# A change to a kernel

A Trainium2 kernel in Tile. Each change is traced through the code before it is run; then its result is given, and at the end why.

## The inputs

From the reference program:

~~~python
D_MODEL = 1024
BATCH = 1
SEQ = 256
DEPTH = 2
CHUNK = 64
RET_HEADS = 4
RET_QK_DIM = 256
RET_V_DIM = 512
RET_QK_W = RET_HEADS * RET_QK_DIM
RET_V_W = RET_HEADS * RET_V_DIM
ROPE_THETA = 10000.0
CONV_CH = D_MODEL
CONV_WIDTH = 31
MEM_LEN = 256
X_HEADS = 4
X_HEAD_DIM = D_MODEL // X_HEADS
FFN_DIM = 2816
FFN_CONV_WIDTH = 3
IN_SPLITS = (RET_QK_W, RET_QK_W, RET_V_W, RET_V_W, 2 * CONV_CH, 2 * D_MODEL)
IN_W = sum(IN_SPLITS)
RMS_EPS = 1e-6
LN_EPS = 1e-5
kernel_name = "hybrid_retention_conformer_stream_block"
_drawn_inputs = setup_inputs
def setup_inputs(seed: int = 0) -> dict:
    key = jax.random.key(seed)
    ks = iter(jax.random.split(key, 32))
    f32 = jnp.float32
    L, D = DEPTH, D_MODEL
    def w(shape, fan_in):
        return jax.random.normal(next(ks), shape, f32) * (fan_in ** -0.5)
    def gain(shape):
        return 1.0 + 0.02 * jax.random.normal(next(ks), shape, f32)
    def bias(shape):
        return 0.02 * jax.random.normal(next(ks), shape, f32)
    x = jax.random.normal(next(ks), (BATCH, SEQ, D), f32)
    mem = jax.random.normal(next(ks), (BATCH, MEM_LEN, D), f32)
    positions = jnp.broadcast_to(jnp.arange(SEQ, dtype=jnp.int32)[None, :], (BATCH, SEQ))
    return {
        "x": x,
        "mem": mem,
        "positions": positions,
        "norm_mix_g": gain((L, D)),
        "w_in": w((L, D, IN_W), D),
        "b_gate": bias((L, 2 * D)),
        "ret_gn_g": gain((L, RET_V_W)),
        "w_ret_out": w((L, RET_V_W, D), RET_V_W),
        "conv_dw_w": w((L, CONV_WIDTH, CONV_CH), CONV_WIDTH),
        "conv_dw_b": bias((L, CONV_CH)),
        "conv_ln_g": gain((L, CONV_CH)),
        "conv_ln_b": bias((L, CONV_CH)),
        "w_conv_out": w((L, CONV_CH, D), CONV_CH),
        "b_conv_out": bias((L, D)),
        "w_mix_out": w((L, D, D), D),
        "norm_xattn_g": gain((L, D)),
        "norm_mem_g": gain((L, D)),
        "w_xq": w((L, D, D), D),
        "w_xkv": w((L, D, 2 * D), D),
        "w_xo": w((L, D, D), D),
        "norm_ffn_g": gain((L, D)),
        "w_up": w((L, D, 2 * FFN_DIM), D),
        "ffn_dw_w": w((L, FFN_CONV_WIDTH, FFN_DIM), FFN_CONV_WIDTH),
        "ffn_dw_b": bias((L, FFN_DIM)),
        "w_down": w((L, FFN_DIM, D), FFN_DIM),
        "norm_final_g": gain((D,)),
    }
def setup_inputs(seed=0):
    import zlib
    import numpy as np
    out = dict(_drawn_inputs(seed))
    spreads = {}
    factors = {'b_gate': 8.0,
     'ret_gn_g': 5.891,
     'conv_dw_b': 2.724,
     'conv_ln_g': 4.966,
     'conv_ln_b': 5.858,
     'b_conv_out': 3.632,
     'norm_xattn_g': 8.0,
     'norm_mem_g': 8.0,
     'norm_ffn_g': 2.809,
     'ffn_dw_b': 4.129,
     'norm_final_g': 2.85}
    for name, (base, spread) in spreads.items():
        noise = np.random.default_rng([zlib.crc32(name.encode()), seed]).standard_normal(out[name].shape)
        drawn = base * np.exp(spread * noise) if base else spread * noise
        out[name] = __import__('jax').numpy.asarray(drawn.astype(out[name].dtype))
    for name, factor in factors.items():
        out[name] = (out[name] * factor).astype(out[name].dtype)
    return out
~~~

## The kernel

This version passes the check below.

~~~python
from contextlib import ExitStack
import concourse.bass as bass
import concourse.tile as tile
from concourse import mybir
from concourse._compat import with_exitstack
F32 = mybir.dt.float32
F32R = mybir.dt.float32r
I32 = mybir.dt.int32
AF = mybir.ActivationFunctionType
ALU = mybir.AluOpType
P = 128
D = 1024
KT = 8
N = 256
DEPTH = 2
HEADS = 4
TAPS = 31
FFN = 2816
FT = 22
CHUNK = 64
RMS_EPS = 1e-6
LN_EPS = 1e-5
MAGIC = 12582912.0
COLS = {}
_at = 0
for _n, _w in (("norm_mix_g", 8), ("b_gate", 16), ("ret_gn_g", 16), ("conv_dw_w", 8 * TAPS),
               ("conv_dw_b", 8), ("conv_ln_g", 8), ("conv_ln_b", 8), ("b_conv_out", 8),
               ("norm_xattn_g", 8), ("norm_mem_g", 8), ("norm_ffn_g", 8),
               ("ffn_dw_w", FT * 3), ("ffn_dw_b", FT)):
    COLS[_n] = (_at, _w)
    _at += _w
LAYER_COLS = _at
N_COLS = DEPTH * LAYER_COLS + 8
Q0, K0, V0, G0, C0, S0 = 0, 4, 8, 16, 24, 32
RAWS = 4
UNITS = 4
BLOCKS = 5
BANKS = 7
TEMPS = 8
ROT_BY = 20
CONV_END = 1
MEM_AT = 6
def by_token(x):
    return x.rearrange("p k n -> p (k n)").rearrange("p (t d) -> p t d", t=2)
class Split(tuple):
    def __new__(cls, tile):
        self = super().__new__(cls, (tile[:, :, 0, :], tile[:, :, 1, :]))
        self.tile = tile
        return self
def urgent(fn):
    def wrapped(self, *args, **kwargs):
        with self.tc.high_priority():
            return fn(self, *args, **kwargs)
    return wrapped
class Trunk:
    def __init__(self, ctx, tc, io):
        self.tc, self.nc, self.io = tc, tc.nc, io
        pool = lambda name, bufs, **kw: ctx.enter_context(tc.tile_pool(name=name, bufs=bufs, **kw))
        self.cp = pool("const", 1)
        self.wp = pool("weights", 3)
        self.bp = pool("blocks", 1)
        self.sp = pool("small", 2)
        self.pp = pool("psum", 1, space=bass.MemoryType.PSUM)
        self.steps = []
        self.uid = 0
        self.raws = {}
        self.streaming = False
        self.planned = 0
        self.background = []
    def nm(self, s):
        self.uid += 1
        return f"{s}_{self.uid}"
    def blocks(self, dt=F32):
        return self.bp.tile([P, 2, KT, N], dt, name=self.nm("blk"), tag="blk", bufs=BLOCKS)
    def block(self):
        return self.blocks()[:, 0]
    def halved(self):
        return Split(self.bp.tile([P, KT, 2, N], F32R, name=self.nm("blk"), tag="blk", bufs=BLOCKS))
    def small(self, shape, tag, dt=F32, bufs=2):
        return self.sp.tile([P] + list(shape), dt, name=self.nm(tag), tag=tag, bufs=bufs)
    def temp(self, dt=F32):
        return self.sp.tile([P, 2, N], dt, name=self.nm("t2"), tag="t2", bufs=TEMPS)
    def bank(self, tag="mm", bufs=BANKS):
        return self.pp.tile([P, 2, N], F32, name=self.nm(tag), tag=tag, bufs=bufs)
    def banks(self):
        return [self.bank(), self.bank()]
    def par(self, name, layer, j, w=1):
        at = COLS[name][0] + layer * LAYER_COLS + j
        return self.params[:, at:at + w]
    def step(self, fn, *units):
        self.steps.append((fn, units))
        self.planned += len(units)
    def pair(self, name, layer, c):
        src = self.io[name][layer, c]
        return (src, 0, KT, P), (src, 1024, KT, P)
    def token_pair(self, name, layer, c):
        src = self.io[name][layer, c]
        return (src, 0, 2, 512), (src, 1024, 2, 512)
    def fetch(self, src, parts=1):
        key = (src.tensor.name, src.offset)
        if key not in self.raws:
            raw = self.wp.tile([P, 2048], F32, name=self.nm("raw"), tag="raw", bufs=RAWS)
            n = src.shape[1] // parts
            for i in range(parts):
                self.nc.sync.dma_start(raw[:, i * n:i * n + n], src[:, i * n:i * n + n])
            self.raws[key] = raw
        return self.raws[key]
    def prepare(self, src, at, kt, cols):
        nc, n = self.nc, kt * cols
        raw = self.fetch(src)[:, at:at + n]
        hi = self.wp.tile([P, 1024], F32R, name=self.nm("whi"), tag="whi", bufs=UNITS)
        lo = self.wp.tile([P, 1024], F32R, name=self.nm("wlo"), tag="wlo", bufs=UNITS)
        nc.scalar.activation(hi[:, :n], raw, AF.Copy)
        nc.vector.tensor_tensor(lo[:, :n], raw, hi[:, :n].bitcast(F32), op=ALU.subtract)
        v = lambda t: t[:, :n].rearrange("p (k c) -> p k c", k=kt)
        return v(hi), v(lo)
    def run(self):
        units = [(i, u) for i, s in enumerate(self.steps) for u in s[1]]
        ready, nxt, done = {}, 0, 0
        for i, (fn, mine) in enumerate(self.steps):
            while self.streaming and nxt < len(units) and nxt < done + UNITS:
                c, u = units[nxt]
                ready.setdefault(c, []).append(self.prepare(*u))
                nxt += 1
            fn(*ready.pop(i, []))
            done += len(mine)
            for work in self.background if mine else ():
                items = work["items"]
                left = max(work["by"] - done, 0) // len(mine) + 1
                work["due"] = work["due"] + len(items) / left if items else 0.0
                while items and (work["due"] >= 1.0 or left == 1):
                    items.pop(0)()
                    work["due"] -= 1.0
    def spread_out(self, by):
        work = {"items": [], "by": by, "due": 0.0}
        self.background.append(work)
        return work
    def split(self, src, hi, lo):
        self.nc.scalar.activation(hi, src, AF.Copy)
        self.nc.vector.tensor_tensor(lo, src, hi.bitcast(F32), op=ALU.subtract)
    def feat(self, out, w, u, k0=0, first=True, last=True):
        (wh, wl), (uh, ul) = w, u
        kt = wh.shape[1]
        for k in range(kt):
            a, b = first and k == 0, last and k == kt - 1
            self.nc.tensor.matmul(out, wh[:, k, :], uh[:, k0 + k, :], start=a, stop=False)
            self.nc.tensor.matmul(out, wh[:, k, :], ul[:, k0 + k, :], start=False, stop=False)
            self.nc.tensor.matmul(out, wl[:, k, :], uh[:, k0 + k, :], start=False, stop=b)
    def wide(self, ps, w, u, first=True, last=True):
        kt = w[0].shape[1]
        for k in range(kt):
            self.nc.tensor.matmul(ps, w[0][:, k, :], u.tile[:, k], start=first and k == 0, stop=False)
            self.nc.tensor.matmul(ps[:, 0, :], w[1][:, k, :], u[0][:, k, :], start=False, stop=last and k == kt - 1)
    def wides(self, w, u):
        pair = self.banks()
        for f in range(2):
            self.wide(pair[f], w[f], u)
        return pair
    def add_up(self, pair):
        t = self.temp()
        for f, ps in enumerate(pair):
            self.nc.scalar.activation(t[:, f, :], ps[:, 1, :], AF.Copy)
            self.nc.vector.tensor_tensor(t[:, f, :], ps[:, 0, :], t[:, f, :], op=ALU.add)
        return t
    def tok(self, outs, ws, u, half):
        uh, ul = u
        for i, (wh, wl) in enumerate(ws):
            for j in range(2):
                k = 4 * half + 2 * i + j
                for t, out in enumerate(outs):
                    ts = slice(t * P, t * P + P)
                    mm = lambda a, b, p, q: self.nc.tensor.matmul(out, a[:, k, ts], b[:, j, :], start=p, stop=q)
                    mm(uh, wh, k == 0, False)
                    mm(uh, wl, False, False)
                    mm(ul, wh, False, k == KT - 1)
    def flat_banks(self):
        return [x.rearrange("p t n -> p (t n)") for x in self.banks()]
    def halves(self, x):
        t = self.temp()[:, 0, :]
        self.nc.vector.tensor_tensor(t, x[:, 0, :], x[:, 1, :], op=ALU.add)
        return t
    def tok_sum(self, parts):
        ps = self.bank("nrm", 1)
        for i in range(2):
            for j, t in enumerate(parts):
                self.nc.tensor.matmul(ps[:, 0, i:i + 1], t[:, i * P:i * P + P], self.ones[:, 0:1],
                                      start=j == 0, stop=j == len(parts) - 1)
        return ps
    def spread(self, pending):
        ps, col = pending
        for t in range(2):
            self.nc.tensor.matmul(ps[:, 1, t * P:t * P + P], col[:, t:t + 1].to_broadcast([P, P]), self.ident,
                                  start=True, stop=True)
        return ps[:, 1, :]
    def rsqrt(self, ps, eps):
        m, r = self.small([2], "rs_m"), self.small([2], "rs_r")
        self.nc.vector.tensor_scalar(m, ps[:, 0, 0:2], 1.0 / D, eps, op0=ALU.mult, op1=ALU.add)
        self.nc.gpsimd.tensor_tensor(r, m, self.mhalf, op=ALU.pow)
        return ps, r
    def ssq_add(self, k, n, h):
        nc, q = self.nc, self.temp()
        nc.scalar.activation(q[:, :n, :], h, AF.Square)
        last = self.gain == "final"
        if last and k >= 6:
            self.ssq += [q[:, i, :] for i in range(n)]
            return
        if k and n == 2:
            a = self.temp()
            nc.vector.tensor_tensor(a, self.ssq, q, op=ALU.add)
            q = a
        elif k:
            nc.vector.tensor_tensor(self.ssq[:, k % 2, :], self.ssq[:, k % 2, :], q[:, 0, :], op=ALU.add)
            q = self.ssq
        self.ssq = [self.halves(q)] if k + n == (6 if last else KT) else q
    def rms_scale(self):
        return self.rsqrt(self.tok_sum(self.ssq), RMS_EPS)
    def begin(self, gain=None):
        def fn():
            self.ssq, self.gain = None, gain
            if gain == "final":
                self.out = self.block()
            elif gain:
                self.early = self.halved()
        self.step(fn)
    def gained(self, k, n):
        nc = self.nc
        if self.gain == "final":
            for i in range(k, k + n):
                at = DEPTH * LAYER_COLS + i
                nc.scalar.activation(self.out[:, i, :], self.h[:, i, :], AF.Copy, scale=self.params[:, at:at + 1])
        elif self.gain:
            for i in range(k, k + n):
                hi, lo = (x[:, i, :] for x in self.early)
                g = self.par(*self.gain, i)
                nc.scalar.activation(hi, self.h[:, i, :], AF.Copy, scale=g)
                nc.vector.scalar_tensor_tensor(lo, self.h[:, i, :], g, hi.bitcast(F32), op0=ALU.mult,
                                               op1=ALU.subtract)
    def both(self, ps, w, u, midway=None):
        uh, ul = u
        for k in range(KT):
            if midway and k == KT // 2:
                midway()
            for f in range(2):
                (wh, wl), out = w[f], ps[:, f, :]
                a, b = k == 0 and f == 0, k == KT - 1
                mm = lambda x, y, a, b: self.nc.tensor.matmul(out, x[:, k, :], y[:, k, :], start=a, stop=b,
                                                              skip_group_check=True)
                mm(wh, uh, a, False)
                mm(wh, ul, False, False)
                mm(wl, uh, False, b)
    def each(self, ps, w, u, midway=None):
        for f in range(2):
            self.feat(ps[:, f, :], w[f], u)
            if midway and f == 0:
                midway()
    @urgent
    def scaled(self, ps):
        t = self.temp()
        self.nc.vector.tensor_tensor(t, ps, self.rstd.unsqueeze(1).to_broadcast([P, 2, N]), op=ALU.mult)
        return t
    def ahead(self, chunks, normalise):
        held = []
        def fn(*w, i, evac):
            ps = self.bank()
            held.append((ps, evac))
            midway = {1: self.scale_of_h, 2: normalise}.get(i)
            (self.each if i else self.both)(ps, w, self.early, midway)
            if i >= 2:
                for ps, evac in held:
                    evac(self.scaled(ps))
                held.clear()
        for i, (units, evac) in enumerate(chunks):
            self.step(lambda *w, i=i, evac=evac: fn(*w, i=i, evac=evac), *units)
    @urgent
    def scale_of_h(self):
        self.pending = self.rms_scale()
    @urgent
    def normalise(self, gname, layer):
        r = self.spread(self.pending)
        self.rstd = self.small([N], "rstd", bufs=1)
        self.nc.scalar.activation(self.rstd, r, AF.Copy)
        return self.normed(self.h, r, gname, layer)
    def normed(self, h, rstd, gname, layer):
        nc = self.nc
        s = self.halved()
        for j in range(KT // 2):
            u = self.temp()
            for i in range(2):
                k = 2 * j + i
                nc.vector.scalar_tensor_tensor(u[:, i, :], h[:, k, :], self.par(gname, layer, k),
                                               rstd, op0=ALU.mult, op1=ALU.mult)
            self.split(u, *(x[:, 2 * j:2 * j + 2, :] for x in s))
        return s
    @urgent
    def residual(self, banks, k):
        n = len(banks)
        h = self.h[:, k:k + n, :]
        for f, ps in enumerate(banks):
            for i in range(2):
                self.nc.vector.tensor_tensor(h[:, f, :], ps[:, i, :], h[:, f, :], op=ALU.add)
        self.ssq_add(k, n, h)
        self.gained(k, n)
    def setup(self):
        nc, io = self.nc, self.io
        const = lambda shape, name, dt=F32: self.cp.tile([P] + shape, dt, name=name)
        self.ones = const([P], "ones")
        nc.vector.memset(self.ones, 1.0)
        self.mhalf = const([2], "mhalf")
        nc.vector.memset(self.mhalf, -0.5)
        warm = self.small([1], "warm", bufs=1)
        nc.scalar.activation(warm, self.ones[:, 0:1], AF.Square)
        self.params = const([N_COLS], "params")
        self.h = const([KT, N], "h")
        self.ident = const([P], "ident")
        self.decay = const([HEADS, 384], "decay")
        self.freq, self.pos = const([1], "freq"), const([N], "pos", I32)
        self.cos, self.sin = const([N], "cos"), const([N], "sin")
        first, second, third = (self.pair("w_in", 0, c)[0][0] for c in (C0 + 4, C0, C0 + 5))
        def x(j):
            nc.sync.dma_start(self.h[:, 2 * j:2 * j + 2, :], io["x"][:, 2 * j * N:(2 * j + 2) * N])
        nc.sync.dma_start(self.params[:, :KT], io["params"][:, :KT])
        x(0)
        self.fetch(first, 2)
        x(1)
        x(2)
        x(3)
        self.fetch(second)
        nc.sync.dma_start(self.ident, io["ident"])
        self.fetch(third)
        nc.sync.dma_start(self.params[:, KT:], io["params"][:, KT:])
        nc.sync.dma_start(self.freq, io["freq"])
        nc.sync.dma_start(self.pos, io["pos"].partition_broadcast(P))
        nc.sync.dma_start(self.decay, io["decay"])
        self.begin(("norm_mix_g", 0))
        def split_first():
            for k in range(0, KT, 2):
                self.gained(k, 2)
            self.streaming = True
        def squares():
            for k in range(0, KT, 2):
                self.ssq_add(k, 2, self.h[:, k:k + 2, :])
        self.step(split_first)
        self.step(squares)
    def rotary_tables(self):
        nc, V = self.nc, self.nc.vector
        room = self.block()
        ang, lo, acc, r, f, g, r2, f2 = (room[:, i, :] for i in range(8))
        hi_r = self.small([N], "ang_h", F32R, bufs=1)
        hi = hi_r.bitcast(F32)
        def first():
            V.tensor_copy(f, self.pos)
            V.tensor_scalar(ang, f, self.freq, None, op0=ALU.mult)
            V.tensor_copy(hi_r, ang)
            V.tensor_tensor(lo, ang, hi, op=ALU.subtract)
            V.memset(acc, 0.0)
        def frac(f, r):
            V.tensor_scalar(r, f, MAGIC, MAGIC, op0=ALU.add, op1=ALU.subtract)
            V.tensor_tensor(f, f, r, op=ALU.subtract)
        def product(part, c, most, f, r):
            if most * c < 0.25:
                V.scalar_tensor_tensor(acc, part, c, acc, op0=ALU.mult, op1=ALU.add)
                return
            V.tensor_scalar(r, part, c, MAGIC, op0=ALU.mult, op1=ALU.add)
            V.tensor_scalar(r, r, MAGIC, None, op0=ALU.subtract)
            V.scalar_tensor_tensor(f, part, c, r, op0=ALU.mult, op1=ALU.subtract)
            if most * c >= 2.0 ** 22:
                frac(f, r)
            V.tensor_tensor(acc, acc, f, op=ALU.add)
        def waves():
            V.tensor_scalar(g, acc, 0.25, None, op0=ALU.add)
            frac(acc, r)
            frac(g, r2)
        def tables():
            nc.scalar.activation(self.sin, acc, AF.Sin, scale=TWO_PI)
            nc.scalar.activation(self.cos, g, AF.Sin, scale=TWO_PI)
        pieces = [first]
        for c in TURNS:
            pieces.append(lambda c=c: product(hi, c, 2.0 ** 31, f, r))
            pieces.append(lambda c=c: product(lo, c, 2.0 ** 19, f2, r2))
        return pieces + [waves, tables]
    def fetch_memory(self):
        raw = self.wp.tile([P, 2048], F32, name=self.nm("raw"), tag="raw", bufs=RAWS)
        self.nc.sync.dma_start(raw, self.io["mem"])
        self.mem_raw = raw.rearrange("p (k n) -> p k n", k=KT)
    def memory(self, layer):
        nc = self.nc
        m = self.mem_raw
        mine, self.gain = self.ssq, None
        for k in range(0, KT, 2):
            self.ssq_add(k, 2, m[:, k:k + 2, :])
        r = self.spread(self.rms_scale())
        self.ssq = mine
        self.mem = self.normed(m, r, "norm_mem_g", layer)
        self.xk = self.halved()
    def mem_k(self, layer, c):
        def fn(*w):
            pr = slice(2 * c, 2 * c + 2)
            pair = self.wides(w, self.mem)
            self.split(self.add_up(pair), self.xk[0][:, pr, :], self.xk[1][:, pr, :])
        self.step(fn, *self.pair("w_xkv", layer, c))
    def mem_v(self, layer, c):
        def fn(*w):
            if c == 0:
                t = self.blocks(F32R)
                self.xv = t[:, 0], t[:, 1]
            if c % 2 == 0:
                self.xv_ps = self.flat_banks()
            self.tok(self.xv_ps, w, self.mem, c % 2)
            if c % 2:
                at = slice(c // 2 * 512, c // 2 * 512 + 512)
                for t in range(2):
                    self.split(self.xv_ps[t], *(by_token(x)[:, t, at] for x in self.xv))
        self.step(fn, *self.token_pair("w_xkv", layer, 4 + c))
    def mixer(self, layer):
        nc, io, L = self.nc, self.io, layer
        X = {}
        X["taps"] = self.spread_out(0)
        def alloc_conv():
            t = self.blocks()
            X["c"], X["cc"] = t[:, 0], t[:, 1]
        def start():
            X["u"] = self.normalise("norm_mix_g", L)
        def in_step(c, evac):
            def fn(*w):
                ps = self.bank()
                for f in range(2):
                    self.feat(ps[:, f, :], w[f], X["u"])
                evac(ps)
            self.step(fn, *self.pair("w_in", L, c))
        def tap0(k):
            nc.scalar.activation(X["cc"][:, k, :], X["c"][:, k, :], AF.Identity,
                                 scale=self.par("conv_dw_w", L, k * TAPS + TAPS - 1),
                                 bias=self.par("conv_dw_b", L, k))
        def tap(k0, s):
            m = N - s
            t = self.small([4, N], "prod", bufs=2)
            for i in range(4):
                k = k0 + i
                nc.scalar.activation(t[:, i, :m], X["c"][:, k, :m], AF.Copy,
                                     scale=self.par("conv_dw_w", L, k * TAPS + TAPS - 1 - s))
            cc = X["cc"][:, k0:k0 + 4, s:]
            nc.vector.tensor_tensor(cc, cc, t[:, :, :m], op=ALU.add)
        def ev_b(ps):
            X["sb"] = self.temp()
            nc.scalar.activation(X["sb"], ps, AF.Sigmoid)
        def ev_a(ps, j):
            nc.vector.tensor_tensor(X["c"][:, 2 * j:2 * j + 2, :], ps, X["sb"], op=ALU.mult)
            tap0(2 * j)
            tap0(2 * j + 1)
            if j % 2:
                for s in range(1, TAPS):
                    X["taps"]["items"].append(lambda s=s: tap(2 * j - 2, s))
        self.step(alloc_conv)
        if L == 0:
            by = self.planned + ROT_BY
            self.step(lambda: self.spread_out(by)["items"].extend(self.rotary_tables()))
        in_b = lambda j: in_step(C0 + 4 + j, ev_b)
        in_a = lambda j: in_step(C0 + j, lambda ps: ev_a(ps, j))
        ahead = [(self.pair("w_in", L, C0 + 4 * (i % 2 == 0) + i // 2),
                  ev_b if i % 2 == 0 else lambda ps, j=i // 2: ev_a(ps, j)) for i in range(4)]
        self.ahead(ahead, start)
        for j in range(2, 4):
            in_b(j)
            in_a(j)
        def rot(ps, out):
            a, b = self.temp(), self.temp()
            bc = lambda t: t.unsqueeze(1).to_broadcast([P, 2, N])
            nc.vector.tensor_tensor(a, ps, bc(self.cos), op=ALU.mult)
            nc.vector.tensor_tensor(b, ps, bc(self.sin), op=ALU.mult)
            nc.vector.tensor_tensor(out[:, 0, :], a[:, 0, :], b[:, 1, :], op=ALU.subtract)
            nc.vector.tensor_tensor(out[:, 1, :], a[:, 1, :], b[:, 0, :], op=ALU.add)
        def scores(h):
            ps = self.bank().rearrange("p t n -> p (t n)")
            q, k = X["q", h], X["k", h]
            for t in range(2):
                nc.tensor.matmul(ps[:, 0:256], k[:, t, 0:128], q[:, t, :], start=t == 0, stop=t == 1)
            for t in range(2):
                nc.tensor.matmul(ps[:, 256:384], k[:, t, 128:256], q[:, t, 128:256],
                                 start=t == 0, stop=t == 1)
            X["s", h] = self.small([384], "sm")
            nc.vector.tensor_tensor(X["s", h], ps[:, 0:384], self.decay[:, h, :], op=ALU.mult)
        def attend(h):
            s, v = X["s", h], X["v", h]
            for n in range(2):
                ps = self.bank().rearrange("p t n -> p (t n)")
                nc.tensor.matmul(ps, s[:, n * P:n * P + P], v[:, 0, :], start=True, stop=n == 0)
                if n == 1:
                    nc.tensor.matmul(ps, s[:, 256:384], v[:, 1, :], start=False, stop=True)
                bs = self.small([6], "bs")
                nc.vector.bn_stats(bs, ps)
                mv = self.small([2], "mv")
                nc.vector.bn_aggr(mv, bs)
                ve = self.small([1], "ve")
                nc.vector.tensor_scalar(ve, mv[:, 1:2], LN_EPS, None, op0=ALU.add)
                rs = self.small([1], "rs")
                nc.gpsimd.tensor_tensor(rs, ve, self.mhalf[:, 0:1], op=ALU.pow)
                nm = self.small([1], "nmr")
                nc.vector.tensor_scalar(nm, mv[:, 0:1], rs, -1.0, op0=ALU.mult, op1=ALU.mult)
                o = self.temp().rearrange("p t n -> p (t n)")
                nc.scalar.activation(o, ps, AF.Identity, scale=rs, bias=nm)
                nc.vector.tensor_tensor(o, o, X["g", h][:, n, :], op=ALU.mult)
                X["o", h, n] = o
        def gate(h):
            pt = [self.bank() for _ in range(2)]
            for n in range(2):
                for f in range(4):
                    nc.tensor.transpose(pt[f // 2][:, f % 2, n * P:n * P + P],
                                        X["o", h, n][:, f * P:f * P + P], self.ident)
            hi, lo = X["y"][h // 2]
            r = (h % 2) * 4
            for f in range(4):
                src, gain = pt[f // 2][:, f % 2, :], self.par("ret_gn_g", L, 4 * h + f)
                yh, yl = hi[:, r + f, :], lo[:, r + f, :]
                nc.scalar.activation(yh, src, AF.Copy, scale=gain)
                nc.vector.scalar_tensor_tensor(yl, src, gain, yh.bitcast(F32), op0=ALU.mult, op1=ALU.subtract)
        def token_step(nm, at, fun, h, j):
            def fn(*w):
                if j == 0:
                    X[nm, "ps"] = self.flat_banks()
                self.tok(X[nm, "ps"], w, X["u"], j)
                if j:
                    X[nm, h] = self.small([2, 512], nm, bufs=1)
                    for t in range(2):
                        nc.scalar.activation(X[nm, h][:, t, :], X[nm, "ps"][t], fun)
            self.step(fn, *self.token_pair("w_in", L, at + 2 * h + j))
        v_step = lambda h, j: token_step("v", V0, AF.Copy, h, j)
        def ev_qk(nm, h):
            def fn(ps):
                X[nm, h] = self.small([2, N], nm, bufs=1)
                rot(ps, X[nm, h])
            return fn
        def alloc_y():
            X["y"] = self.halved(), self.halved()
        self.step(alloc_y)
        q = lambda h: in_step(Q0 + h, ev_qk("q", h))
        k = lambda h: in_step(K0 + h, ev_qk("k", h))
        g = lambda h: [token_step("g", G0, AF.Silu, h, j) for j in range(2)]
        do = lambda f, h: self.step(lambda: f(h))
        v_step(0, 0)
        v_step(0, 1)
        q(0)
        k(0)
        g(0)
        do(scores, 0)
        for h in range(1, HEADS):
            q(h)
            do(attend, 0) if h == 1 else None
            k(h)
            v_step(h, 0)
            do(gate, h - 1) if h > 1 else None
            v_step(h, 1)
            do(gate, 0) if h == 1 else None
            do(scores, h)
            g(h)
            do(attend, h)
        def alloc_gates():
            t = self.blocks()
            X["gt"] = t[:, 0], t[:, 1]
        self.step(alloc_gates)
        for j in range(8):
            def ev(ps, j=j):
                for i in range(2):
                    k = 2 * j + i
                    nc.scalar.activation(X["gt"][k // 8][:, k % 8, :], ps[:, i, :], AF.Sigmoid,
                                         bias=self.par("b_gate", L, k))
            in_step(S0 + j, ev)
            if j == 1:
                do(gate, 3)
        def conv_end():
            X["taps"]["by"] = self.planned - 1
            self.step(lambda: conv_norm(self))
        for f in range(KT):
            def fn(*w, f=f):
                if f % 2 == 0:
                    X["ps"] = self.banks()
                for b in range(2):
                    self.wide(X["ps"][f % 2], w[b], X["y"][b], first=b == 0, last=b == 1)
                if f % 2:
                    m = X["gt"][0][:, f - 1:f + 1, :]
                    nc.vector.tensor_tensor(m, self.add_up(X["ps"]), m, op=ALU.mult)
            self.step(fn, *self.pair("w_ret_out", L, f))
            if f == MEM_AT - 2:
                self.step(self.fetch_memory)
            if f == MEM_AT:
                self.step(lambda: self.memory(L))
            if f == CONV_END:
                conv_end()
        def pair_sum(b):
            x, y = (self.small([4, N], "prod", bufs=2) for _ in range(2))
            nc.vector.tensor_tensor(x, b[:, 0:4, :], b[:, 4:8, :], op=ALU.add)
            nc.vector.tensor_tensor(y[:, 0:2, :], x[:, 0:2, :], x[:, 2:4, :], op=ALU.add)
            return self.tok_sum([self.halves(y)])
        @urgent
        def conv_norm(self):
            cc, sq = X["cc"], X["c"]
            ps = pair_sum(cc)
            mu = self.small([2], "mu")
            nc.scalar.activation(mu, ps[:, 0, 0:2], AF.Copy, scale=1.0 / D)
            bc = lambda t: t.unsqueeze(1).to_broadcast([P, KT, N])
            nc.vector.tensor_tensor(cc, cc, bc(self.spread((ps, mu))), op=ALU.subtract)
            nc.scalar.activation(sq, cc, AF.Square)
            r = self.spread(self.rsqrt(pair_sum(sq), LN_EPS)).unsqueeze(1).to_broadcast([P, 2, N])
            X["z"] = self.halved()
            for j in range(KT // 2):
                pr = slice(2 * j, 2 * j + 2)
                nc.vector.tensor_tensor(cc[:, pr, :], cc[:, pr, :], r, op=ALU.mult)
                for k in range(2 * j, 2 * j + 2):
                    nc.scalar.activation(cc[:, k, :], cc[:, k, :], AF.Silu,
                                         scale=self.par("conv_ln_g", L, k),
                                         bias=self.par("conv_ln_b", L, k))
                self.split(cc[:, pr, :], *(x[:, pr, :] for x in X["z"]))
        def alloc_mm():
            X["mm"] = self.halved()
        self.step(alloc_mm)
        for j in range(4):
            def fn(*w, j=j):
                ps = self.add_up(self.wides(w, X["z"]))
                t = self.temp()
                for f in range(2):
                    k = 2 * j + f
                    nc.vector.scalar_tensor_tensor(t[:, f, :], ps[:, f, :], self.par("b_conv_out", L, k),
                                                   X["gt"][1][:, k, :], op0=ALU.add, op1=ALU.mult)
                pr = slice(2 * j, 2 * j + 2)
                m = X["gt"][0][:, pr, :]
                nc.vector.tensor_tensor(m, m, t, op=ALU.add)
                self.split(m, X["mm"][0][:, pr, :], X["mm"][1][:, pr, :])
            self.step(fn, *self.pair("w_conv_out", L, j))
        self.mem_k(L, 0)
        self.begin(("norm_xattn_g", L))
        for j in range(4):
            def fn(*w, j=j):
                self.residual(self.wides(w, X["mm"]), 2 * j)
            self.step(fn, *self.pair("w_mix_out", L, j))
    def cross(self, layer):
        nc, io, L = self.nc, self.io, layer
        X = {}
        @urgent
        def scale(self):
            X["r"] = self.small([2], "xr", bufs=1)
            nc.vector.tensor_scalar(X["r"], self.rms_scale()[1], 0.0625, None, op0=ALU.mult)
        self.mem_k(L, 1)
        def q_step(h):
            def fn(*w):
                X["q", h] = self.temp(F32R), self.temp(F32R)
                self.split(self.add_up(self.wides(w, self.early)), *X["q", h])
            self.step(fn, *self.pair("w_xq", L, h))
        def three(out, a, b, first, last):
            self.nc.tensor.matmul(out, a[0], b[0], start=first, stop=False)
            self.nc.tensor.matmul(out, a[0], b[1], start=False, stop=False)
            self.nc.tensor.matmul(out, a[1], b[0], start=False, stop=last)
        def scores(h):
            ps = self.bank()
            for t in range(2):
                for k in range(2):
                    three(ps[:, t, :], [x[:, k, t * P:t * P + P] for x in X["q", h]],
                          [x[:, 2 * h + k, :] for x in self.xk], k == 0, k == 1)
            mx = self.small([2], "mx")
            nc.vector.tensor_reduce(mx, ps, op=ALU.max, axis=mybir.AxisListType.X)
            nb = self.small([2], "nb")
            nc.vector.scalar_tensor_tensor(nb, mx, -1.0, X["r"], op0=ALU.mult, op1=ALU.mult)
            p = self.temp()
            sm = self.small([2], "smx")
            for t in range(2):
                nc.scalar.activation(p[:, t, :], ps[:, t, :], AF.Exp, scale=X["r"][:, t:t + 1],
                                     bias=nb[:, t:t + 1], accum_out=sm[:, t:t + 1])
            rc = self.small([2], "rc")
            nc.vector.reciprocal(rc, sm)
            for t in range(2):
                nc.vector.tensor_scalar(p[:, t, :], p[:, t, :], rc[:, t:t + 1], None, op0=ALU.mult)
            X["p", h] = p
        def turn(h):
            pt = self.bank()
            for t in range(2):
                for m in range(2):
                    nc.tensor.transpose(pt[:, m, t * P:t * P + P], X["p", h][:, t, m * P:m * P + P], self.ident)
            X["p", h] = self.temp(F32R), self.temp(F32R)
            self.split(pt, *X["p", h])
        def attend(h):
            s = X["p", h]
            if h == 0:
                X["o"] = self.halved()
            ps = self.bank()
            for f in range(2):
                at = slice(h * 256 + f * P, h * 256 + f * P + P)
                for m in range(2):
                    three(ps[:, f, :], [by_token(x)[:, m, at] for x in self.xv], [x[:, m, :] for x in s],
                          m == 0, m == 1)
            self.split(ps, X["o"][0][:, 2 * h:2 * h + 2, :], X["o"][1][:, 2 * h:2 * h + 2, :])
        do = lambda f, h: self.step(lambda: f(h))
        q_step(0)
        self.step(lambda: scale(self))
        self.mem_k(L, 2)
        q_step(1)
        do(scores, 0)
        self.mem_k(L, 3)
        q_step(2)
        do(scores, 1)
        q_step(3)
        do(scores, 2)
        self.mem_v(L, 0)
        do(turn, 0)
        do(scores, 3)
        self.mem_v(L, 1)
        do(attend, 0)
        do(turn, 1)
        self.mem_v(L, 2)
        do(attend, 1)
        do(turn, 2)
        self.mem_v(L, 3)
        do(turn, 3)
        do(attend, 2)
        do(attend, 3)
        self.begin(("norm_ffn_g", L))
        for j in range(4):
            def fn(*w, j=j):
                self.residual(self.wides(w, X["o"]), 2 * j)
            self.step(fn, *self.pair("w_xo", L, j))
    def ffn(self, layer):
        nc, io, L = self.nc, self.io, layer
        X = {}
        def start():
            X["u"] = self.normalise("norm_ffn_g", L)
            X["a"] = []
        ahead = []
        for j in range(FT // 2):
            def up(w):
                return self.add_up(self.wides(w, X["u"]))
            def gate(x, j):
                g = self.temp()
                wt = lambda k, i: self.par("ffn_dw_w", L, 3 * k + i)
                for f in range(2):
                    k = 2 * j + f
                    nc.scalar.activation(g[:, f, :], x[:, f, :], AF.Identity, scale=wt(k, 2),
                                         bias=self.par("ffn_dw_b", L, k))
                for s in (1, 2):
                    for f in range(2):
                        k = 2 * j + f
                        nc.vector.scalar_tensor_tensor(g[:, f, s:], x[:, f, :N - s], wt(k, 2 - s), g[:, f, s:],
                                                       op0=ALU.mult, op1=ALU.add)
                nc.scalar.activation(g, g, AF.Silu)
                X["g"] = g
            def val(ps, j):
                a = self.temp()
                nc.vector.tensor_tensor(a, ps, X["g"], op=ALU.mult)
                if j % 4 == 0:
                    X["a"].append(self.halved())
                hi, lo = X["a"][j // 4]
                pr = slice(2 * (j % 4), 2 * (j % 4) + 2)
                self.split(a, hi[:, pr, :], lo[:, pr, :])
            chunks = [(self.pair("w_up", L, 11 + j), lambda ps, j=j: gate(ps, j)),
                      (self.pair("w_up", L, j), lambda ps, j=j: val(ps, j))]
            if j < 2:
                ahead += chunks
            if j == 1:
                self.ahead(ahead, start)
            if j >= 2:
                for units, evac in chunks:
                    self.step(lambda *w, evac=evac: evac(up(w)), *units)
        self.begin(("norm_mix_g", L + 1) if L + 1 < DEPTH else "final")
        for f in range(KT):
            def fn(*w, f=f):
                if f % 2 == 0:
                    X["ps"] = self.banks()
                for b in range(3):
                    self.wide(X["ps"][f % 2], w[b], X["a"][b], first=b == 0, last=b == 2)
                if f >= KT - 2:
                    self.residual([X["ps"][f % 2]], f)
                elif f % 2:
                    self.residual(X["ps"], f - 1)
            most, rest = io["w_down"][L, f], io["w_down_rest"][L, f // 2]
            self.step(fn, (most, 0, KT, P), (most, 1024, KT, P), (rest, f % 2 * 768, 6, P))
    def final(self):
        def fn():
            nc = self.nc
            r = self.spread(self.rms_scale())
            y = self.block()
            for j in range(4):
                pr = slice(2 * j, 2 * j + 2)
                nc.vector.tensor_tensor(y[:, pr, :], self.out[:, pr, :], r.unsqueeze(1).to_broadcast([P, 2, N]),
                                        op=ALU.mult)
                queue = nc.scalar if j % 2 else nc.sync
                queue.dma_start(self.io["y"][:, 2 * j * N:(2 * j + 2) * N], y[:, pr, :])
        self.step(fn)
def _turns():
    from fractions import Fraction
    import math
    pi = Fraction(314159265358979323846264338327950288419716939937510, 10 ** 50)
    rest, out = 1 / (2 * pi), []
    for _ in range(5):
        e = math.floor(math.log2(float(rest)))
        q = Fraction(2) ** (e - 11)
        c = (rest // q) * q
        out.append(float(c))
        rest -= c
    return out
TURNS = _turns()
TWO_PI = 6.283185307179586
@with_exitstack
def trunk(ctx: ExitStack, tc, io):
    t = Trunk(ctx, tc, io)
    t.setup()
    for layer in range(DEPTH):
        t.mixer(layer)
        t.cross(layer)
        t.ffn(layer)
    t.final()
    t.run()
def kernel(x, mem, positions, norm_mix_g, w_in, b_gate, ret_gn_g, w_ret_out, conv_dw_w, conv_dw_b,
           conv_ln_g, conv_ln_b, w_conv_out, b_conv_out, w_mix_out, norm_xattn_g, norm_mem_g, w_xq,
           w_xkv, w_xo, norm_ffn_g, w_up, ffn_dw_w, ffn_dw_b, w_down, norm_final_g):
    import numpy as np
    import concourse.bacc as bacc
    from concourse.bass_utils import run_bass_kernel_spmd
    def cols_on_partitions(a):
        a = np.asarray(a)
        return a.reshape(N, KT, P).transpose(2, 1, 0).reshape(P, KT * N)
    def chunks(w, ks, cols, split=None):
        w = np.asarray(w)
        ll, kk, ff = w.shape
        w = w.reshape(ll, ks, P, ff // cols, cols // P, P)
        w = w.transpose(0, 3, 2, 4, 1, 5) if split is None else w.transpose(0, 3, 2, 1, 4, 5)
        return np.ascontiguousarray(w).reshape(ll, ff // cols, P, ks * cols)
    def token_chunks(w):
        w = np.asarray(w)
        ll, kk, ff = w.shape
        w = w.reshape(ll, 2, 4, P, ff // 512, 512).transpose(0, 4, 1, 3, 2, 5)
        return np.ascontiguousarray(w).reshape(ll, ff // 256, P, 2048)
    def mixed(w, a, b):
        w = np.asarray(w)
        parts = [chunks(w[:, :, :a], 8, 256), token_chunks(w[:, :, a:b])]
        if b < w.shape[2]:
            parts.append(chunks(w[:, :, b:], 8, 256))
        return np.concatenate(parts, axis=1)
    per_layer = dict(norm_mix_g=norm_mix_g, b_gate=b_gate, ret_gn_g=ret_gn_g, conv_dw_w=conv_dw_w,
                     conv_dw_b=conv_dw_b, conv_ln_g=conv_ln_g, conv_ln_b=conv_ln_b, b_conv_out=b_conv_out,
                     norm_xattn_g=norm_xattn_g, norm_mem_g=norm_mem_g, norm_ffn_g=norm_ffn_g,
                     ffn_dw_w=ffn_dw_w, ffn_dw_b=ffn_dw_b)
    blocks = []
    for layer in range(DEPTH):
        for name in COLS:
            a = np.asarray(per_layer[name])[layer]
            if a.ndim == 1:
                a = a.reshape(-1, P).T
            else:
                taps = a.shape[0]
                a = a.reshape(taps, -1, P).transpose(2, 1, 0).reshape(P, -1)
            blocks.append(a)
    blocks.append(np.asarray(norm_final_g).reshape(-1, P).T)
    params = np.ascontiguousarray(np.concatenate(blocks, axis=1))
    n = np.arange(N)
    visible = (n[None, :] // CHUNK) >= (n[:, None] // CHUNK)
    decay = np.zeros((P, HEADS, 384), np.float32)
    for h in range(HEADS):
        g = 1.0 - 2.0 ** (-5.0 - h)
        full = np.where(visible, g ** np.abs(n[None, :] - n[:, None]), 0.0) / 16.0
        decay[:, h, :256] = full[:128]
        decay[:, h, 256:] = full[128:, 128:]
    freq = (1.0 / (10000.0 ** (np.arange(0, 256, 2) / 256.0))).astype(np.float32).reshape(P, 1)
    arrays = {
        "x": cols_on_partitions(x), "mem": cols_on_partitions(mem),
        "pos": np.asarray(positions).reshape(-1), "params": params,
        "decay": decay, "ident": np.eye(P, dtype=np.float32), "freq": freq,
        "w_in": mixed(w_in, 2048, 6144), "w_ret_out": chunks(w_ret_out, 16, 128, "k"),
        "w_conv_out": chunks(w_conv_out, 8, 256), "w_mix_out": chunks(w_mix_out, 8, 256),
        "w_xq": chunks(w_xq, 8, 256), "w_xkv": mixed(w_xkv, 1024, 2048), "w_xo": chunks(w_xo, 8, 256),
        "w_up": chunks(w_up, 8, 256), "w_down": chunks(np.asarray(w_down)[:, :2048], 16, 128, "k"),
        "w_down_rest": chunks(np.asarray(w_down)[:, 2048:], 6, 256),
    }
    nc = bacc.Bacc("TRN2", target_bir_lowering=False, num_devices=1)
    io, feeds = {}, {}
    for name, a in arrays.items():
        a = np.ascontiguousarray(a)
        feeds[f"in_{name}_dram"] = a
        io[name] = nc.dram_tensor(f"in_{name}_dram", a.shape, mybir.dt.from_np(a.dtype), kind="ExternalInput").ap()
    io["y"] = nc.dram_tensor("out_0_dram", (P, KT * N), F32, kind="ExternalOutput").ap()
    with tile.TileContext(nc, schedule_with_timeline_sim=True) as tc:
        trunk(tc, io)
    r = run_bass_kernel_spmd(nc, [feeds], core_ids=[0])
    y = r.results[0]["out_0_dram"].reshape(P, KT, N).transpose(2, 1, 0)
    return np.ascontiguousarray(y).reshape(1, N, D)
~~~

## The check

Each version is built for the chip and then run in the instruction-level simulator with its race detector on. The run must end, and the outputs must be finite and agree with the reference within bounds. A version can fail by a data race, a semaphore race, a deadlock, NaN or inf, wrong values, a read of memory that it has not written, or a refusal by the build. The simulator fills memory that was never written with NaN and refuses most reads of bytes that still belong to an earlier tile. Tile gives a tile its slot at its first write; tiles of one tag take their slots in the order in which the code first writes them, while other ready work may be reordered; a deadlock over slots is found when the kernel is built. The race detector takes semaphore waits and drains, with what follows from them, as order. Queue order serves between TensorE's matmuls and transposes, except in the row-tile case below; on another engine it does not order a compute instruction's write after an earlier compute instruction's read, whatever the distance. It also counts as data races, when nothing orders them, two engines on one PSUM bank and 32-partition quadrant, reads included; two matmuls from different row tiles of one tiling mode into one bank and quadrant; and two Pool instructions in which different Q7 cores both read or both write the same 16 partitions, the cores being counted from each operand's start partition. A wait on an engine's compute instruction covers its earlier compute instructions. Most reads of SBUF or PSUM bytes last written under another tensor's name are refused, padding included.

## Change 1, to the kernel above

~~~diff
--- before.py
+++ after.py
@@ -35,6 +35,7 @@
 RAWS = 4
 UNITS = 4
 BLOCKS = 5
+WARM = 8
 BANKS = 7
 TEMPS = 8
 ROT_BY = 20
@@ -264,7 +265,7 @@
             ps = self.bank()
             held.append((ps, evac))
             midway = {1: self.scale_of_h, 2: normalise}.get(i)
-            (self.each if i else self.both)(ps, w, self.early, midway)
+            (self.each if i else self.both)(ps, w or self.first, self.early, midway)
             if i >= 2:
                 for ps, evac in held:
                     evac(self.scaled(ps))
@@ -316,14 +317,17 @@
         self.freq, self.pos = const([1], "freq"), const([N], "pos", I32)
         self.cos, self.sin = const([N], "cos"), const([N], "sin")
         first, second, third = (self.pair("w_in", 0, c)[0][0] for c in (C0 + 4, C0, C0 + 5))
+        ps = self.bank("nrm", 1)
+        for _ in range(WARM):
+            nc.tensor.matmul(ps[:, 0, 0:P], self.ones, self.ones, start=True, stop=True)
         def x(j):
             nc.sync.dma_start(self.h[:, 2 * j:2 * j + 2, :], io["x"][:, 2 * j * N:(2 * j + 2) * N])
+        by_k = lambda t, j: t.rearrange("p (f n) -> p f n", f=2)[:, :, 2 * j * P:(2 * j + 2) * P]
+        raw = self.wp.tile([P, 2048], F32, name=self.nm("raw"), tag="raw", bufs=RAWS)
         nc.sync.dma_start(self.params[:, :KT], io["params"][:, :KT])
-        x(0)
-        self.fetch(first, 2)
-        x(1)
-        x(2)
-        x(3)
+        for j in range(4):
+            x(j)
+            nc.sync.dma_start(by_k(raw, j), by_k(first, j))
         self.fetch(second)
         nc.sync.dma_start(self.ident, io["ident"])
         self.fetch(third)
@@ -333,8 +337,13 @@
         nc.sync.dma_start(self.decay, io["decay"])
         self.begin(("norm_mix_g", 0))
         def split_first():
-            for k in range(0, KT, 2):
-                self.gained(k, 2)
+            t = self.blocks(F32R)
+            hi, lo = (t[:, i].rearrange("p k n -> p (k n)") for i in range(2))
+            for j in range(4):
+                self.gained(2 * j, 2)
+                self.split(by_k(raw, j), by_k(hi, j), by_k(lo, j))
+            v = lambda t: t.rearrange("p (f k c) -> p f k c", f=2, k=KT)
+            self.first = [(v(hi)[:, f], v(lo)[:, f]) for f in range(2)]
             self.streaming = True
         def squares():
             for k in range(0, KT, 2):
@@ -456,7 +465,7 @@
             self.step(lambda: self.spread_out(by)["items"].extend(self.rotary_tables()))
         in_b = lambda j: in_step(C0 + 4 + j, ev_b)
         in_a = lambda j: in_step(C0 + j, lambda ps: ev_a(ps, j))
-        ahead = [(self.pair("w_in", L, C0 + 4 * (i % 2 == 0) + i // 2),
+        ahead = [(self.pair("w_in", L, C0 + 4 * (i % 2 == 0) + i // 2) if i or L else (),
                   ev_b if i % 2 == 0 else lambda ps, j=i // 2: ev_a(ps, j)) for i in range(4)]
         self.ahead(ahead, start)
         for j in range(2, 4):
~~~

### Trace

1. Hunks in order.
 - `WARM = 8`: a constant.
 - `ahead`: `w or self.first` replaces `w`, so a step without units takes `self.first`.
 - `setup`: eight matmuls into a "nrm" bank; a hand-made "raw" tile replaces `fetch(first, 2)`, loaded in four parts between the four `x(j)`.
 - `split_first`: a new "blk" tile `t` in F32R (16 KiB per partition), filled by four `split` calls; `self.first` is built from it.
 - `mixer`: for `i == 0` and `L == 0` the unit tuple becomes `()`. This changes `self.planned`, and `done` in `run`.

2. Warm-up matmuls. `ps[:, 0, 0:P]` is 128 fp32 columns of one bank. Both operands are `self.ones`, F32 [128,128], written by `memset` earlier under that name. Each matmul has start and stop, and nobody reads the result. The "nrm" tag has one slot, and the next tile there is the `tok_sum` bank in `scale_of_h`. Does its write follow? Both are TensorE writes, and the Trainium skill's PSUM page says matmuls land in issue order there. All use the full array, so no row tiles are involved.

3. The raw tile. `by_k` views [P,2048] as f=2 by n=1024 and takes columns 256j to 256j+255 of each half. j=0 gives 0..255 and 1024..1279; j=3 gives 768..1023 and 1792..2047. The four parts cover 2048 columns. The DRAM side has the same view, with contiguous 256-element runs. "raw" slots used early: raw, second, third, which is 3 of `RAWS = 4`. The key of `first` is not in `self.raws`; does anything fetch it again? Chunk C0+4 of layer 0 is asked for only by the `i == 0` entry, now `()`, so no duplicate fetch occurs.

4. `split_first`. `t[:, i]` is [P, 8, 256], flattened to 2048; `by_k(hi, j)` has shape [P,2,256], the same as `by_k(raw, j)`. ScalarE writes F32R `hi`, then VectorE computes raw minus hi into `lo`: two SBUF inputs, both starting at partition 0. `v(hi)` is "p (f k c)" with f=2, k=8, c=128, matching the layout `prepare` gave (`at` 0 and 1024, kt 8). `self.first[f]` is then (wh, wl), each [P,8,128], as `both` wants. All parts are written before step `i=0` reads them.

5. "blk" slots, five. First writes up to the end of `ahead` `i=2`: early, first, room, u, conv. That is five tiles. The next is y0, written in `gate(0)`. By then early is free (its last reader is `i=3`), and first is free after `i=0`. At `alloc_gates` the live set is conv, u, y0, y1, gt, also five, provided room is finished. No cycle over slots appears here.

6. Steps without units. In `run`, `ready.pop(0-unit step, [])` gives `[]`, so `w` is `()` and `w or self.first` picks the list. `nxt < done + UNITS` still works, since units are listed only where present. `ahead` `i=0` calls `both`, whose `midway` is None.

7. `done` drives `background`. What does losing two units do to the deadlines? The rotary work has `by = self.planned + ROT_BY`, computed before `ahead`. `planned` is 0 there, as the setup steps have no units, so by = 20 in both versions.

8. Old count: `ahead` 4 chunks × 2 = 8; `in_b`/`in_a` for j=2,3 another 8, making 16; `v_step(0, 0)` 18; `v_step(0, 1)` 20. At done = 20, left = 0 // 2 + 1 = 1, so the loop emptied `items`, including `tables`, just before `q(0)`. `ROT_BY = 20` was exact.

9. New count: `ahead` gives 6 (i=0 has none), then 14 after j=3, 16 after `v_step(0, 0)`, 18 after `v_step(0, 1)`, and 20 only after `q(0)`. The `i=0` step also skips the background loop because `mine` is empty.

10. Does the pacing empty `items` by done = 18 anyway? There are 1 + 10 + 2 = 13 pieces.
 - done 2: left 10, due 1.30, pops 1, 12 remain.
 - done 4: left 9, due 1.63, 11 remain.
 - done 6: left 8, due 2.01, pops 2, 9 remain.
 - done 8: left 7, due 1.29, 8 remain.
 - done 10: left 6, due 1.63, 7 remain.
 - done 12: left 5, due 2.03, 5 remain.
 - done 14: left 4, due 1.28, 4 remain.
 - done 16: left 3, due 1.61, 3 remain.
 - done 18: left 2, due 2.11, pops 2, 1 remains.
 
 The one left is the last of `pieces`: `tables`.

11. `tables` holds the only writes to `self.sin` and `self.cos` (`nc.scalar.activation(self.sin, acc, AF.Sin, ...)` and the same for cos). `q(0)` runs `fn(*w)`, which calls `evac(ps)`, then `rot`: `nc.vector.tensor_tensor(a, ps, bc(self.cos), op=ALU.mult)`. Only after `fn` returns does done become 20 and `tables` get issued. The code order is thus a read of cos and sin with no earlier write. Tile derives its dependencies from that order, so the read is not held behind the later write; the write would be held behind the read.

12. Could other ready work be reordered to cure it? The later Sin activations write what `rot` reads, a write-after-read edge, so they stay behind. `setup` allocates cos and sin with `const` and does not fill them. The bytes are unwritten at that read.

13. Other deadlines. `X["taps"]["by"] = self.planned - 1` uses `planned`, which dropped by the same two, so it stays consistent with `done`. In layer 1 the tuple is full and there is no rotary work.

14. Weighing. Layout, slots, PSUM and unit selection close. The shifted unit count does not: on every schedule, head 0's query rotation reads the cosine and sine tables before their only writer. The first symptom forecast is a read of never-written memory; a NaN on the way is the same fault seen later, and a build complaint about a tile read before its first write is a lesser possibility.

Verdict before the run: it reads memory that it has not written, or goes out of bounds (chance of passing: 3 in 100).

### Result

The version read memory that it had not written, or went out of bounds.

~~~text
RuntimeError: Attempt to read data for sbuf tensor cos_82 (id: 15) accessed memory that's uninitialized
~~~

## Trying a fix

Step 11 found this fault, with the count in steps 9 and 10: `cos_82` is `self.cos`, which `rot` reads in `q(0)` while `tables` is still queued. The deadline must fall at done = 18, after `v_step(0, 1)`, so `ROT_BY` has to lose the same two units.

~~~diff
--- before.py
+++ after.py
@@ -39,5 +39,5 @@
 BANKS = 7
 TEMPS = 8
-ROT_BY = 20
+ROT_BY = 18
 CONV_END = 1
 MEM_AT = 6
~~~

With by = 18, left becomes 1 after `v_step(0, 1)`, and the loop empties all pieces, `tables` included, before `q(0)`. The sines and cosines then precede every `rot`. Still untested past this read are the values through `self.first`; they and the five "blk" slots close on recount, and `room` keeps its place before `u`. The tap deadlines already follow `planned`. The remaining risk is a second fault hidden behind the first. Chance of passing: 93 in 100.

The patched version passed the check.

The run confirms that `tables` now comes before `q(0)` and that no further fault shows in the simulator; the patched version was not run on a chip. The patch cures the fault and keeps the whole change. It gives up one paced slot: the 13 pieces spread over nine counted steps, against ten with `ROT_BY = 20`. The try was too strict in saying that `ROT_BY` has to lose both units: with `ROT_BY = 19`, `left` at done = 18 is 1 // 2 + 1 = 1 as well, so by the code 19 would also empty `items` before `q(0)` (not run). A step that empties `items` before `q(0)` would mend it too. No run tested a hunk alone.

## Why change 1 failed

The rule, from the check and the message, is that most reads of unwritten bytes are refused, the read of cos in `rot` among them; the code's trace order gives the read no earlier write to depend on.

In the original kernel the same lines were safe: the first chunk's two units made the count reach the deadline before `q(0)`, so `left` was 1 and everything popped.

A chip would be harmed too (not run): by the code, head 0's query would be rotated by whatever those SBUF bytes held.

The trace in hindsight. Steps 8 to 11 decided it, and they hold: the unit count before `q(0)`, and the pacing that leaves one piece. The repair changes one constant and passes, so in the simulator the warm-up matmuls, the four-part load, the "blk" slots and the `w or self.first` path examined in steps 2 to 6 raise no fault in the patched version; for the chip they stay not run. The trace named no second fault, and the run showed none.

To carry over. When a change removes counted units from a step list that paces background work, recount every deadline expressed in those units, and check that each table's writer is popped before the step that first reads it.
